# A change to a kernel

A Trainium2 kernel in Tile. Each change is traced through the code before it is run; then its result is given, and at the end why.

## The inputs

From the reference program:

~~~python
D_MODEL = 1024
BATCH = 1
SEQ = 512
DEPTH = 1
CTX_LEN = 256
GRID_W = 64
CHUNK = 128
RET_HEADS = 4
RET_DK = 256
RET_DV = 256
RET_W = RET_HEADS * RET_DK
ML_HEADS = 4
ML_DK = 256
ML_DV = 256
ML_W = ML_HEADS * ML_DK
CONV_W = 3
N_ML_GATES = 4 * ML_HEADS
N_GROUPS = 4
EXP_PER_GROUP = 8
N_EXPERTS = N_GROUPS * EXP_PER_GROUP
TOP_K = 2
D_EXPERT = 512
MOE_BLOCK = 128
DN_ALPHA = (2 * DEPTH) ** 0.25
DN_BETA = (8 * DEPTH) ** -0.25
ROPE_BASE = 10000.0
LN_EPS = 1e-5
NEG_INF = -1e30
IN_SIZES = [RET_W, RET_W, RET_W, RET_W, ML_W, ML_W, ML_W, ML_W, N_ML_GATES, D_MODEL, D_MODEL]
IN_COLS = int(sum(IN_SIZES))
IN_SPLITS = np.cumsum(IN_SIZES)[:-1].tolist()
kernel_name = "hybrid_retention_mlstm_hmoe_dit"
F32 = jnp.float32
_first_inputs = setup_inputs
_narrow_inputs = setup_inputs
~~~

The reference program's inputs, by name, type and shape:

~~~text
x: float32 [1, 512, 1024]
c: float32 [1, 1024]
ctx: float32 [1, 256, 1024]
c_ctx: float32 [1024]
w_ada: float32 [1, 1024, 6144]
b_ada: float32 [1, 6144]
w_in: float32 [1, 1024, 10256]
b_mgate: float32 [1, 16]
ml_conv_w: float32 [1, 3, 2048]
ml_conv_b: float32 [1, 2048]
ret_decay_logit: float32 [1, 2, 4]
w_ret_branch: float32 [1, 1024, 1024]
w_ml_branch: float32 [1, 1024, 1024]
w_out: float32 [1, 1024, 1024]
ln1_g: float32 [1, 1024]
ln1_b: float32 [1, 1024]
w_rg: float32 [1, 1024, 4]
b_rg: float32 [1, 4]
w_re: float32 [1, 1024, 32]
b_re: float32 [1, 32]
w_e1: float32 [1, 32, 1024, 512]
w_e3: float32 [1, 32, 1024, 512]
w_e2: float32 [1, 32, 512, 1024]
ln2_g: float32 [1, 1024]
ln2_b: float32 [1, 1024]
~~~

## The kernel

This version passes the check below. Parts that the changes do not touch are left out, as marked.

~~~python
from contextlib import ExitStack
import numpy as np
import concourse.bass as bass
import concourse.tile as tile
from concourse import mybir
F32 = mybir.dt.float32
F32R = mybir.dt.float32r
BF = mybir.dt.bfloat16
I32 = mybir.dt.int32
AF = mybir.ActivationFunctionType
OP = mybir.AluOpType
AX = mybir.AxisListType
PSUM = bass.MemoryType.PSUM
DRAM = bass.MemoryType.DRAM
P = 128
D = 1024
T = 512
TC = 256
NK = 8
# ... lines 20 to 23 left out
YB = 3
# ... lines 25 to 45 left out
        np.eye(P, dtype=f),
# ... lines 47 to 54 left out
def build(tc, I, out, dbg=None):
    nc = tc.nc
    V, S, G, PE, SP = nc.vector, nc.scalar, nc.gpsimd, nc.tensor, nc.sync
# ... lines 58 to 61 left out
    def f32(t):
        return t.bitcast(F32) if t.dtype == F32R else t
# ... lines 64 to 72 left out
    SP.dma_start(small, I["small"][:, 0:192])
    ident = small[:, 0:128]
    iota = small[:, 128:192]
    w_in = I["w_in"][0]
# ... lines 77 to 81 left out
        V.tensor_scalar(b, v.bitcast(I32), 1, None, op0=OP.logical_shift_right)
# ... lines 83 to 103 left out
        V.tensor_scalar(z, e, 2.0, None, op0=OP.add)
# ... lines 105 to 111 left out
        V.scalar_tensor_tensor(w, w, 1.0, z, op0=OP.add, op1=OP.mult)
        V.tensor_scalar(z, x, 0.0, None, op0=OP.min)
# ... lines 114 to 134 left out
    pj = stg.enter_context(tc.tile_pool(name="pj", bufs=2, space=PSUM))
    pq = ES()
    pac = pq.enter_context(tc.tile_pool(name="pac", bufs=4, space=PSUM))
# ... lines 138 to 167 left out
    ahead = ready.append
# ... lines 169 to 186 left out
    sp0 = st.enter_context(tc.tile_pool(name="s0", bufs=1))
    sw = st.enter_context(tc.tile_pool(name="sw", bufs=2))
    sps = st.enter_context(tc.tile_pool(name="sps", bufs=1, space=PSUM))
    def columns(name, h):
        c = COL[name] + 256 * h
        return w_in[:, c:c + 256]
    crow = sp0.tile([16, P], F32, name="crow")
    SP.dma_start(crow[0:8, :], I["c"][0].rearrange("(j p) -> j p", p=P))
    SP.dma_start(crow[8:16, :], I["c_ctx"].rearrange("(j p) -> j p", p=P))
    xt = {}
    def row_load(i, src):
        t = sw.tile([P, 2, D], F32, tag="xt", name="xt")
        SP.dma_start(t, src.rearrange("(i p) d -> p i d", p=P))
        xt[i], xt[i + 1] = t[:, 0, :], t[:, 1, :]
    row_load(2, I["x"][0, 0:256])
    row_load(4, I["x"][0, 256:512])
    wada, brow, raws = {}, {}, []
    for n in (0, 2, 1, 3):
        wada[n] = sw.tile([P, NK, 512], F32, tag="wada", name="wada", bufs=3)
        SP.dma_start(wada[n], I["w_ada"][0, :, n * 512:(n + 1) * 512].rearrange("(j p) f -> p j f", p=P))
        brow[n] = sw.tile([1, 512], F32, tag="brow", name="brow")
        SP.dma_start(brow[n], I["b_ada"][0:1, n * 512:(n + 1) * 512])
        if n == 2:
            raws = [piece_raw(columns(a, 0)) for a in ("rq", "rk")]
            row_load(0, I["ctx"][0])
    lg0 = modp.tile([P, 8], F32, name="lg0")
    SP.dma_start(lg0, I["ret_decay_logit"][0].rearrange("(o a) b -> o (a b)", o=1).to_broadcast([P, 8]))
    ones32 = sp0.tile([1, 32], F32, name="ones32")
    V.memset(ones32, 1.0)
    cst = sp0.tile([P, NK, 32], F32, name="cst")
    csg = sp0.tile([P, 16], F32, name="csg")
    xs = sp0.tile([P, 6, 2], F32, name="xs")
    rstd = sp0.tile([P, 6], F32, name="rstd")
    xn = sp0.tile([P, NK, 6 * P], F32, name="xn")
    mod = sp0.tile([P, 16, 2], F32, name="mod")
    scp = sp0.tile([P, NK, 2], F32, name="scp")
    def row_norm(tiles):
        for i in tiles:
            bn = sw.tile([P, 2, 6], F32, tag="bn", name="bn")
            for k in range(2):
                V.bn_stats(bn[:, k, :], xt[i][:, k * 512:(k + 1) * 512])
            V.bn_aggr(xs[:, i, :], bn.rearrange("p a b -> p (a b)"))
        a, b = tiles[0], tiles[-1] + 1
        V.tensor_copy(rstd[:, a:b], rsqrt(sw, xs[:, a:b, 1], [P, b - a], EPS, tag=f"rs{b - a}"))
        for i in tiles:
            V.tensor_scalar(xt[i], xt[i], xs[:, i, 0:1], rstd[:, i:i + 1], op0=OP.subtract, op1=OP.mult)
    def row_turn(tiles):
        a, b = tiles[0], tiles[1] + 1
        for j in range(0, NK, 2):
            px = pj.tile([P, 2, 2, P], F32, tag="pj", name="px")
            for jj in range(2):
                for i in range(2):
                    PE.transpose(px[:, jj, i, :], xt[tiles[i]][:, (j + jj) * P:(j + jj + 1) * P], ident)
            S.activation(xn[:, j:j + 2, a * P:b * P], px.rearrange("p j i t -> p j (i t)"), AF.Copy)
    def modulation(n):
        w = wada[n]
        pm = sps.tile([P, 512], F32, tag="pm", name="pm")
        for j in range(NK):
            g = j % 4
            PE.matmul(pm[32 * g:32 * g + 32, :], cst[:, j, :], w[:, j, :], start=(j < 4), stop=(j >= 4 and g > 0))
        PE.matmul(pm[0:32, :], ones32, brow[n], start=False, stop=True)
        part = sw.tile([P, 512], F32, tag="part", name="part")
        S.activation(part, pm, AF.Copy)
        pt = sps.tile([P, 512], F32, tag="pt", name="pt")
        for k in range(4):
            PE.transpose(pt[:, k * P:(k + 1) * P], part[:, k * P:(k + 1) * P], ident)
        V.tensor_reduce(mod[:, 4 * n:4 * n + 4, :], pt.rearrange("p (t g r) -> p t r g", t=4, g=4)[:, :, 0:2, :],
                        axis=AX.X, op=OP.add)
        if n >= 2:
            V.tensor_scalar(scp[:, 4 * n - 8:4 * n - 4, :], mod[:, 4 * n:4 * n + 4, :], 1.0, None, op0=OP.add)
    def modulated(v, js):
        dst, lo, hi = ((u_lat, 256, 768), (u_ctx, 0, 256))[v]
        rest = []
        for j in js:
            uu = sw.tile([P, hi - lo], F32, tag=f"uu{v}", name="uu")
            V.tensor_scalar(uu, xn[:, j, lo:hi], scp[:, j, v:v + 1], mod[:, j, v:v + 1], op0=OP.mult, op1=OP.add)
            S.activation(dst[0][:, j, :], uu, AF.Copy)
            rest.append(lambda j=j, uu=uu: (G if v else V).tensor_sub(dst[1][:, j, :], uu, f32(dst[0][:, j, :])))
            if len(rest) > 1:
                rest.pop(0)()
        rest.pop()()
    first = [[pac.tile([P, T], F32, tag="acc", name="ps_q") for b in range(2)] for a in range(2)]
    EN = mybir.EngineType
    with tc.manual_schedule(engines={EN.PE, EN.DVE, EN.Activation}):
        pc = sps.tile([P, 512], F32, tag="pt", name="pc")[:, 0:16]
        PE.transpose(pc, crow, ident[0:16, 0:16])
        S.activation(csg, pc, AF.Tanh, scale=0.5)
        V.scalar_tensor_tensor(csg, csg, 1.0, pc, op0=OP.add, op1=OP.mult)
        V.tensor_scalar(cs, csg, 0.5, None, op0=OP.mult)
        for v in range(2):
            V.tensor_copy(cst.rearrange("p j (r v) -> p v j r", v=2)[:, v],
# ... lines 278 to 284 stand in the diff
        modulated(0, range(4))
        ws.append(piece_parts(raws[1], True))
        row_norm((0, 1))
        for a in range(2):
            for j in range(4):
                for b in range(2):
                    feat(first[a][b], ws[a], rot_cols(b), u_lat, [j])
                if (a, j) in ((0, 3), (1, 3)):
                    modulation(1 + 2 * a)
        row_turn((0, 1))
        modulated(0, range(4, 8))
        for j in range(4, 8):
            for a in range(2):
                for b in range(2):
                    feat(first[a][b], ws[a], rot_cols(b), u_lat, [j])
        modulated(1, range(NK))
    V.tensor_copy(lg, log_sigmoid(sp0, lg0, [P, 8], tag="lgs"))
    V.tensor_scalar(lgn, lg[:, 4:8], -1.0, None, op0=OP.mult)
    def ml_gates():
        with ES() as es:
            gp = es.enter_context(tc.tile_pool(name="gp", bufs=1, side="right"))
            cum = gp.tile([P, 256], F32, name="cum")
            SP.dma_start(cum, I["small"][:, 384:640])
            graw = gp.tile([P, NK, 16], F32, name="graw")
            SP.dma_start(graw, w_in[:, COL["mg"]:COL["mg"] + 16].rearrange("(j p) f -> p j f", p=P))
            gw = [gp.tile([P, NK, 16], F32R, name=f"gw{s}") for s in range(2)]
            split(gw, graw, lambda a: a)
            bg = gp.tile([16, 1], F32, name="bg")
            SP.dma_start(bg, I["b_mgate"][0].rearrange("(p o) -> p o", o=1))
            rows16 = gp.tile([16, 768], F32, name="rows16")
            ps = pj.tile([16, T], F32, tag="pj", name="ps_gl")
            feat(ps, gw, lambda a: a, u_lat)
            S.activation(rows16[:, 256:768], ps, AF.Identity, bias=bg)
            ps = pj.tile([16, TC], F32, tag="pj", name="ps_gc")
            feat(ps, gw, lambda a: a, u_ctx)
            S.activation(rows16[:, 0:256], ps, AF.Identity, bias=bg)
            yield
            ps = pj.tile([P, 6, 16], F32, tag="pj", name="ps_gt")
# ... lines 323 to 337 left out
            for d in range(2):
                c = slice(4 * d, 4 * d + 4)
                ps = pj.tile([P, 6, 4], F32, tag="pj", name="ps_b")
# ... lines 341 to 346 left out
            for lo, n in ((0, 2), (2, 4)):
                ps = pj.tile([8, n, P], F32, tag="pj", name="ps_a")
# ... lines 349 to 355 left out
            scan = V.tensor_tensor_scan
            scan(MF, A8, zero, 0.0, op0=OP.max, op1=OP.max)
            scan(MB[:, 255::-1], A8[:, 255::-1], zero[:, 0:256], 0.0, op0=OP.max, op1=OP.max)
            V.tensor_copy(MB[:, 768:769], MB[:, 0:1])
            scan(MB[:, 767:255:-1], A8[:, 767:255:-1], zero[:, 0:512], MB[:, 768:769], op0=OP.max, op1=OP.max)
            V.tensor_scalar(neg[0], MF[:, 256:768], -1.0, None, op0=OP.mult)
            V.tensor_scalar(neg[1], MB[:, 257:769], -1.0, None, op0=OP.mult)
            yield
            ps = pj.tile([P, 4, 2, 8], F32, tag="pj", name="ps_m")
            for i in range(4):
                for d in range(2):
                    PE.transpose(ps[:, i, d, :], neg[d][:, i * P:(i + 1) * P], ident[0:8, 0:8])
            for d in range(2):
                c = slice(4 * d, 4 * d + 4)
                V.tensor_sub(emT[:, :, c], ps[:, :, d, c], B[:, 2:6, c])
            S.activation(emT, emT, AF.Exp)
    st.close()
    fp = ES()
    finp = fp.enter_context(tc.tile_pool(name="finp", bufs=1))
    hd = ES()
    qkv = hd.enter_context(tc.tile_pool(name="qkv", bufs=1))
    att = hd.enter_context(tc.tile_pool(name="att", bufs=2))
    pst = hd.enter_context(tc.tile_pool(name="pst", bufs=2, space=PSUM))
    q = [qkv.tile([P, 2, T], F32R, name=f"q{s}") for s in range(2)]
    k = [qkv.tile([P, 2, 768], F32R, name=f"k{s}") for s in range(2)]
    v = [qkv.tile([P, 6, 258], F32R, name=f"v{s}") for s in range(2)]
    G.memset(f32(v[0][:, :, 256:257]), 1.0)
    G.memset(f32(v[0][:, :, 257:258]), 0.0)
    G.memset(f32(v[1][:, :, 256:258]), 0.0)
    def split(dst, src, sl):
        S.activation(sl(dst[0]), src, AF.Copy)
        V.tensor_sub(sl(dst[1]), src, f32(sl(dst[0])))
    def values(name, h):
        w = wcol(name, h)
        for pair in range(3):
            yield
            ps = pj.tile([P, 2, 256], F32, tag="pj", name="ps_v")
            for s in range(2):
                if pair == 0:
                    tok(ps[:, s, :], w, u_ctx, s)
                else:
                    tok(ps[:, s, :], w, u_lat, 2 * pair - 2 + s)
            split(v, ps, lambda a: a[:, 2 * pair:2 * pair + 2, 0:256])
    def gate_tok(name, h, dst, silu):
        w = wcol(name, h)
        for pair in range(2):
            yield
            ps = pj.tile([P, 2, 256], F32, tag="pj", name="ps_g")
            for s in range(2):
                yield
                tok(ps[:, s, :], w, u_lat, 2 * pair + s)
            d = dst[:, 2 * pair:2 * pair + 2, :]
            S.activation(d, ps, AF.Tanh, scale=0.5)
            if silu:
                V.scalar_tensor_tensor(d, d, 1.0, ps, op0=OP.add, op1=OP.mult)
            else:
                V.tensor_scalar(d, d, 1.0, None, op0=OP.add)
    def gate_feat(g, n):
        w = wcol("gr" if g == 0 else "gm", n)
        for c in range(2):
            yield
            ps = pj.tile([P, T], F32, tag="pj", name="ps_t")
            feat(ps, w, lambda a: a[:, c * P:(c + 1) * P], u_lat)
            tg = att.tile([P, T], F32, tag="tg", name="tg")
            S.activation(tg, ps, AF.Tanh, scale=0.5)
            r = 256 * n + c * P
            SP.dma_start(tanh_d[g][r:r + P, :], tg)
    def drain(gen):
        for n, _ in enumerate(gen):
            if n == 2:
                flush()
    def weave(a, b):
        alive = True
        for _ in a:
            if alive:
                alive = next(b, 0) is None
        drain(b)
    def finish(branch, h, qh, hs, gate, eps, silu):
        st_ = att.tile([P, 2, 2], F32, tag="st", name="st")
        for s in range(2):
            bn = att.tile([P, 6], F32, tag="bn", name="bn")
            V.bn_stats(bn, hs[s])
            V.bn_aggr(st_[:, s, :], bn)
        rs = rsqrt(att, st_[:, :, 1], [P, 2], eps, scale=0.5, tag="rs")
        hn = finp.tile([P, 2, 256], F32, tag="hn", name="hn")
        for s in range(2):
            V.tensor_scalar(hn[:, s, :], hs[s], st_[:, s, 0:1], rs[:, s:s + 1], op0=OP.subtract, op1=OP.mult)
        V.tensor_mul(hn, hn, gate[:, 2 * qh:2 * qh + 2, :])
        late.append(lambda: turn(branch, h, qh, hn))
    late = []
    def flush():
        while late:
            late.pop(0)()
    def turn(branch, h, qh, hn):
        pt = pj.tile([P, 2, 256], F32, tag="pj", name="ps_f")
        for c in range(2):
            for s in range(2):
                PE.transpose(pt[:, c, s * P:(s + 1) * P], hn[:, s, c * P:(c + 1) * P], ident)
        rt = finp.tile([P, 2, 256], F32, tag="rt", name="rt")
        S.activation(rt, pt, AF.Copy)
        SP.dma_start(br_d[branch][256 * h:256 * h + 256, 256 * qh:256 * qh + 256].rearrange("(c p) t -> p c t", p=P), rt)
    def scores(kt, qh):
        ps = pst.tile([P, 256], F32, tag="ps_s", name="ps_s")
        for c in range(2):
            mm3(ps, [x[:, c, kt * P:(kt + 1) * P] for x in k], [x[:, c, qh * 256:(qh + 1) * 256] for x in q], c == 0, c == 1)
        return ps
    mrs = ES()
    def mod_rows():
        mw = mrs.enter_context(tc.tile_pool(name="mw", bufs=2, side="right"))
        for n in range(4):
            acc = mw.tile([P, D], F32, tag="macc", name="macc", bufs=1)
            G.memset(acc, 0.0)
            SP.dma_start(acc[0:1, :], I["b_ada"][0:1, (n + 2) * D:(n + 3) * D])
            for j in range(NK):
                w = mw.tile([P, D], F32, tag="mw", name="mw")
                SP.dma_start(w, I["w_ada"][0, j * P:(j + 1) * P, (n + 2) * D:(n + 3) * D])
                S.activation(w, w, AF.Copy, scale=cs[:, j:j + 1])
                G.tensor_add(acc, acc, w)
                yield
            row = mw.tile([1, D], F32, tag="mrow", name="mrow_", bufs=1)
            for c in range(2):
                ps = pj.tile([P, 512], F32, tag="pj", name="ps_m")
                PE.matmul(ps, onesf, acc[:, c * 512:(c + 1) * 512], start=True, stop=True)
                S.activation(row[:, c * 512:(c + 1) * 512], ps[0:1, :], AF.Copy)
            SP.dma_start(mod_d[n:n + 1, :], row)
    rt_s = ES()
    rp = rt_s.enter_context(tc.tile_pool(name="rp", bufs=1))
    r2 = rt_s.enter_context(tc.tile_pool(name="r2", bufs=2))
    trig = rp.tile([P, 2, T], F32, name="trig")
    SP.dma_start(trig, I["trig"].rearrange("p (a t) -> p a t", a=2))
    dpos = rp.tile([P, 1152], F32, name="dpos")
    SP.dma_start(dpos, I["dist"][0])
    dneg = rp.tile([P, 1152], F32, name="dneg")
    SP.dma_start(dneg, I["dist"][1])
    def decay(h):
        e = rp.tile([P, 896 + 640], F32, tag="dec", name="dec")
        t = rp.tile([P, 896], F32, tag="dect", name="dect")
        f, b = lg[:, h:h + 1], lgn[:, h:h + 1]
        S.activation(e[:, 0:896], dpos[:, 0:896], AF.Exp, scale=f)
        S.activation(t, dneg[:, 256:1152], AF.Exp, scale=b)
        G.tensor_mul(e[:, 0:896], e[:, 0:896], t)
        S.activation(e[:, 896:], dpos[:, 512:1152], AF.Exp, scale=f)
        S.activation(t[:, 0:640], dneg[:, 0:640], AF.Exp, scale=b)
        G.tensor_add(e[:, 896:], e[:, 896:], t[:, 0:640])
        return e
    def rotate(dst, off, w, pss=()):
        pss = list(pss)
        for b in range(len(pss), 2):
            yield
            ps = pac.tile([P, T], F32, tag="acc", name="ps_q")
            feat(ps, w, rot_cols(b), u_lat)
            pss.append(ps)
        t1 = r2.tile([P, 2, T], F32, tag="rt1", name="rt1", bufs=1)
        t2 = r2.tile([P, 2, T], F32, tag="rt2", name="rt2", bufs=1)
# ... lines 510 to 515 left out
        split(dst, t1, lambda a: a[:, :, off:off + T])
    def ret_qkv(h, w, dec):
        yield from rotate(q, 0, w, () if h else first[0])
        w = wcol("rk", h, True) if h else ws[1]
        dec.append(decay(h))
        yield from rotate(k, TC, w, () if h else first[1])
        yield
        ps = pj.tile([P, 2, TC], F32, tag="pj", name="ps_k")
# ... lines 524 to 527 left out
    def ret_att(h, dec, gate):
        units = [(qh, kt) for qh in range(2) for kt in range(6)]
        pend = {}
        acc = None
        def front(n):
            qh, kt = units[n]
            ps = scores(kt, qh)
            if kt < 2:
                o = 896 + qh * 256 - kt * P + P
            else:
                o = qh * 256 - (kt - 2) * P + 384
            a = r2.tile([P, 256], F32, tag="a", name="a")
            V.tensor_mul(a, ps, dec[:, o:o + 256])
            hl = [r2.tile([P, 256], F32R, tag=f"a{s}", name=f"a{s}", bufs=3) for s in range(2)]
# ... lines 542 to 546 left out
        for n, (qh, kt) in enumerate(units):
# ... lines 548 to 550 left out
            if n == 8:
                flush()
            if kt == 0:
                acc = pac.tile([P, 2, 256], F32, tag="acc", name="acc")
            hl = pend.pop(n)
            for s in range(2):
                sl = slice(s * P, (s + 1) * P)
                PE.matmul(acc[:, s, :], hl[0][:, sl], v[0][:, kt, 0:256], start=(kt == 0 and s == 0), stop=False)
                PE.matmul(acc[:, s, :], hl[0][:, sl], v[1][:, kt, 0:256], start=False, stop=False)
                PE.matmul(acc[:, s, :], hl[1][:, sl], v[0][:, kt, 0:256], start=False, stop=(kt == 5 and s == 1))
            if kt == 5:
                finish(0, h, qh, [acc[:, 0, :], acc[:, 1, :]], gate, 256.0 * EPS, True)
    nxt = ws[0]
    for h in range(H):
        dec = []
        drain(ret_qkv(h, nxt, dec))
        gate = att.tile([P, 4, 256], F32, tag="gate", name="gate", bufs=1)
# ... lines 568 to 574 left out
        nxt = ready.pop()
        if h == 0:
            mod_step, fill_step = mod_rows(), y_fill()
    drain(mod_step)
    drain(fill_step)
    mrs.close()
    rt_s.close()
    ml_s = ES()
    mp = ml_s.enter_context(tc.tile_pool(name="mp", bufs=1))
    m2 = ml_s.enter_context(tc.tile_pool(name="m2", bufs=2))
    pen = mp.tile([P, 512], F32, name="pen")
    SP.dma_start(pen, I["pen"])
    cw = mp.tile([P, 16, 4], F32, name="cw")
    for j in range(3):
        SP.dma_start(cw[:, :, j:j + 1], I["ml_conv_w"][0, j].rearrange("(f p o) -> p f o", p=P, o=1))
    SP.dma_start(cw[:, :, 3:4], I["ml_conv_b"][0].rearrange("(f p o) -> p f o", p=P, o=1))
    V.tensor_scalar(cw[:, 0:8, :], cw[:, 0:8, :], 0.5, None, op0=OP.mult)
    V.tensor_scalar(cw[:, 8:16, :], cw[:, 8:16, :], 0.5 / 16, None, op0=OP.mult)
    def conv_silu(ps, n, f, dst, c, off):
# ... lines 594 to 599 left out
        V.scalar_tensor_tensor(y, t, 1.0, y, op0=OP.add, op1=OP.mult)
        split(dst, y, lambda a: a[:, c, off:off + n])
    def ml_qkv(h, w):
        for c in range(2):
            yield
            ps = pj.tile([P, T], F32, tag="pj", name="ps_q")
            feat(ps, w, lambda a: a[:, c * P:(c + 1) * P], u_lat)
            conv_silu(ps, T, 2 * h + c, q, c, 0)
        w = wcol("mk", h)
        for c in range(2):
            yield
            ps = pj.tile([P, T], F32, tag="pj", name="ps_k")
            feat(ps, w, lambda a: a[:, c * P:(c + 1) * P], u_lat)
            conv_silu(ps, T, 8 + 2 * h + c, k, c, TC)
        for c in range(2):
            yield
            ps = pj.tile([P, TC], F32, tag="pj", name="ps_k")
            feat(ps, w, lambda a: a[:, c * P:(c + 1) * P], u_ctx)
            conv_silu(ps, TC, 8 + 2 * h + c, k, c, 0)
        yield from values("mv", h)
    def neg_rows(h):
        nm = m2.tile([P, 2, T], F32, tag="nm", name="nm", bufs=1)
        for d in range(2):
            r = 4 * d + h
            ps = pj.tile([P, T], F32, tag="pj", name="ps_n")
# ... lines 625 to 627 left out
    def ml_att(h, nm, gate):
        units = [(qh, kt) for qh in range(2) for kt in range(6)]
        pend = {}
        def span(d, qh, kt):
            if kt < 2:
                return 0, 256, None
            r = kt - 2 - 2 * qh
# ... lines 635 to 641 left out
        def front(n):
            qh, kt = units[n]
            ps = scores(kt, qh)
            res = []
            for d in range(2):
                sp_ = span(d, qh, kt)
                if sp_ is None:
                    res.append(None)
# ... lines 650 to 652 left out
                nmv = nm[:, d, qh * 256 + lo:qh * 256 + hi]
# ... lines 654 to 664 left out
                res.append((hl, lo, hi))
# ... lines 666 to 669 left out
        acc = None
        for n, (qh, kt) in enumerate(units):
# ... lines 672 to 674 left out
            if n == 8:
                flush()
            if kt == 0:
                acc = [[pac.tile([P, 258], F32, tag="acc", name="acc") for s in range(2)] for d in range(2)]
            res = pend.pop(n)
            for d in range(2):
# ... lines 681 to 683 left out
                for s in range(2):
# ... lines 685 to 687 left out
                    last = kt == 2 + 2 * qh + s if d == 0 else kt == 5
                    PE.matmul(acc[d][s], hl[0][:, sl], v[0][:, kt, :], start=(kt == 0), stop=False)
                    PE.matmul(acc[d][s], hl[0][:, sl], v[1][:, kt, :], start=False, stop=False)
                    PE.matmul(acc[d][s], hl[1][:, sl], v[0][:, kt, :], start=False, stop=last)
            if kt == 5:
                hs = []
                for s in range(2):
                    qt = 2 * qh + s
                    rd = m2.tile([P, 2], F32, tag="rd", name="rd")
                    for d in range(2):
                        den = acc[d][s][:, 256:257]
                        V.tensor_scalar(rd[:, d:d + 1], den, -1.0, emT[:, qt, 4 * d + h:4 * d + h + 1],
                                        op0=OP.mult, op1=OP.max)
                        V.tensor_max(rd[:, d:d + 1], den, rd[:, d:d + 1])
                    V.reciprocal(rd, rd)
                    hh = m2.tile([P, 256], F32, tag="hh", name="hh")
                    S.activation(hh, acc[0][s][:, 0:256], AF.Copy, scale=rd[:, 0:1])
                    V.scalar_tensor_tensor(hh, acc[1][s][:, 0:256], rd[:, 1:2], hh, op0=OP.mult, op1=OP.add)
                    hs.append(hh)
                finish(1, h, qh, hs, gate, EPS, False)
    b2 = ES()
    def branch_in(pool, brw, b):
        raw = brw.tile([P, NK, T], F32, tag="brw", name="brw")
        for j in range(0, NK, 2):
            SP.dma_start(raw[:, j:j + 2, :], br_d[b][j * P:(j + 2) * P, :].rearrange("(j p) t -> p j t", p=P))
        hl = [pool.tile([P, NK, T], F32R, name=f"b{b}{s}") for s in range(2)]
        for j in range(NK):
            split(hl, raw[:, j, :], lambda a: a[:, j, :])
        return hl
    for h in range(H):
        nm = neg_rows(h)
        drain(ml_qkv(h, nxt))
        gate = att.tile([P, 4, 256], F32, tag="gate", name="gate", bufs=1)
        def fill(h=h, gate=gate):
            yield from gate_tok("mo", h, gate, False)
            yield from gate_feat(1, h)
            if h + 1 < H:
                ahead(wcol("mq", h + 1))
                return
            w = piece(I["w_ret_branch"][0, :, 0:256])
            us.close()
            rpool = b2.enter_context(tc.tile_pool(name="rpool", bufs=1, side="right", reuse_waits="tile"))
            brw = b2.enter_context(tc.tile_pool(name="brw", bufs=1, side="right", reuse_waits="tile"))
            ahead((w, branch_in(rpool, brw, 0), brw))
        weave(ml_att(h, nm, gate), fill())
        nxt = ready.pop()
    ml_s.close()
    hd.close()
    pq.close()
    if dbg is not None and "br0" in dbg:
        for g in range(2):
            SP.dma_start(dbg[f"tanh{g}"], tanh_d[g])
# ... lines 740 to 745 left out
    def branch(b, hl, wname, w=None):
        for n in range(4):
            w = w if w and n == 0 else piece(I[wname][0, :, 256 * n:256 * n + 256])
            if b == 1:
                w_out(n)
            for c in range(2):
# ... lines 752 to 754 left out
                ps = pj.tile([P, T], F32, tag="pj", name="ps_b")
                feat(ps, w, lambda a: a[:, c * P:(c + 1) * P], hl)
                if b == 0:
                    V.scalar_tensor_tensor(y1[:, f, :], tg, 1.0, ps, op0=OP.add, op1=OP.mult)
                    if f == 1:
                        flush()
# ... lines 761 to 764 left out
    w, rhl, brw = nxt
    branch(0, rhl, "w_ret_branch", w)
# ... lines 767 to 774 left out
    def w_out(n):
        c = slice(256 * n, 256 * n + 256)
        raw = rawp.tile([P, NK, 256], F32, tag="raw", name="raw")
        SP.dma_start(raw, I["w_out"][0, :, c].rearrange("(j p) f -> p j f", p=P))
# ... lines 779 to 781 left out
        G.tensor_mul(raw, raw, g1.rearrange("p (o f) -> p o f", o=1).to_broadcast([P, NK, 256]))
        for k_ in range(0, NK, 2):
            split(wo, raw[:, k_:k_ + 2, :], lambda a: a[:, k_:k_ + 2, c])
    branch(1, mhl, "w_ml_branch")
# ... lines 786 to 793 left out
    def ring_slots(n, side, stack):
        pool = stack.enter_context(tc.tile_pool(name=f"ring{len(slots)}", bufs=1, side=side, reuse_waits="tile"))
# ... lines 796 to 798 left out
    def load(n):
# ... lines 800 to 803 left out
        if m < 2:
            t = pool.tile([P, NK, FE], F32, tag=tag, name=f"w{m}")
            SP.dma_start(t, I[("w_e1", "w_e3")[m]][0, e].rearrange("(p j) f -> p j f", j=NK))
        else:
            t = pool.tile([P, 4, D], F32, tag=tag, name="w2")
            SP.dma_start(t, I["w_e2"][0, e].rearrange("(j p) f -> p j f", p=P))
        W.setdefault(e, []).append(t)
# ... lines 811 to 820 left out
    l1g = rows(bc, "l1g", I["ln1_g"][0])
    l1b = rows(bc, "l1b", I["ln1_b"][0])
    wr = bc.tile([P, NK, 36], F32, name="wr")
    SP.dma_start(wr[:, :, 0:4], I["w_rg"][0].rearrange("(p j) e -> p j e", j=NK))
    SP.dma_start(wr[:, :, 4:36], I["w_re"][0].rearrange("(p j) e -> p j e", j=NK))
    rb = bc.tile([P, 36], F32, name="rb")
    SP.dma_start(rb[:, 0:4], I["b_rg"][0:1, :].to_broadcast([P, 4]))
    SP.dma_start(rb[:, 4:36], I["b_re"][0:1, :].to_broadcast([P, 32]))
    rc = bc.tile([P, 192], F32, name="rc")
    SP.dma_start(rc, I["small"][:, 192:384])
# ... lines 831 to 846 left out
    SP.dma_start(eoff, I["small"][:, 320:352])
# ... lines 848 to 855 left out
    V.tensor_scalar(sc2, sc2, 1.0, None, op0=OP.add)
    def rsqrt1(var, eps):
        v = p2.tile([P, 1], F32, tag="rnv", name="rs_v")
        V.tensor_scalar(v, var, eps, None, op0=OP.add)
# ... lines 860 to 897 left out
    for a, src in enumerate((I["ln1_g"][0], I["ln1_b"][0], mod_d[1], mod_d[2])):
# ... lines 899 to 903 left out
    for hf in range(2):
        js = slice(4 * hf, 4 * hf + 4)
        R = p2.tile([P, D], F32, tag="up", name="R")[:, 0:576].rearrange("p (j a e) -> p j a e", j=4, a=4)
        G.tensor_mul(R[:, :, 3, :], wr[:, js, :], each(2, js))
        G.tensor_mul(R[:, :, 2, :], wr[:, js, :], each(3, js))
        G.tensor_mul(R[:, :, 0, :], R[:, :, 2, :], each(1, js))
        G.tensor_mul(wr[:, js, :], R[:, :, 2, :], each(0, js))
# ... lines 911 to 921 left out
        V.reduce_max(m, src, axis=AX.X)
# ... lines 923 to 928 left out
        V.reduce_max(mx, c, axis=AX.X)
# ... lines 930 to 987 left out
    for i in range(4):
        SP.dma_start(xrs[i], I["x"][0, i * P:(i + 1) * P, :])
    for n in range(RING[0]):
        load(n)
    def affine(z, st, dst, gain, bias, by=lambda a: a):
        mv, rs = st
        V.scalar_tensor_tensor(by(dst), z, mv[:, 0:1], by(gain), op0=OP.subtract, op1=OP.mult)
        V.scalar_tensor_tensor(dst, dst, rs, bias, op0=OP.mult, op1=OP.add)
    def affine_a(z, st, dst, gain, bias, by=lambda a: a, eng=G):
# ... lines 997 to 999 left out
        S.activation(by(dst), z, AF.Identity, bias=nb, scale=rs)
        G.tensor_mul(dst, dst, gain)
        eng.tensor_add(dst, dst, bias)
# ... lines 1003 to 1029 left out
    def turn(i):
        zj = xrs[i].rearrange("p (q j) -> p j q", j=NK)
        for b in range(2):
            ps = pr.tile([P, 512], F32, tag="ps_t", name="ps_t", bufs=2)
            for j in range(4):
                PE.transpose(ps[:, j * P:(j + 1) * P], zj[:, 4 * b + j, :], ident)
            ZT[i, b] = ps
# ... lines 1037 to 1054 left out
    def logits_b(i, dst):
        m2, r2 = TWO[i]
        V.scalar_tensor_tensor(LT[i], C[:, 2, :], m2[:, 0:1], LT[i], op0=OP.mult, op1=OP.add)
        yield
        V.scalar_tensor_tensor(dst, LT[i], r2, C[:, 3, :], op0=OP.mult, op1=OP.add)
# ... lines 1060 to 1077 left out
    with tc.manual_schedule(engines={EN.PE, EN.DVE, EN.Activation, EN.Pool}):
# ... lines 1079 to 1083 left out
        def weave(i):
            product(i, 0, range(3))
            turn(i - 1)
# ... lines 1087 to 1106 left out
        part_1(0, G)
# ... lines 1108 to 1112 left out
        part_2(0, G)
# ... lines 1114 to 1124 left out
        part_1(1, G)
# ... lines 1126 to 1131 left out
        part_2(1, G)
# ... lines 1133 to 1137 left out
        part_1(2, G)
# ... lines 1139 to 1143 left out
        turn(3)
# ... lines 1145 to 1149 left out
        part_2(2, G)
# ... lines 1151 to 1162 left out
        part_1(3, G, hi)
        part_2(3, G, hi)
# ... lines 1165 to 1175 left out
    V.tensor_scalar(nblk, cnt, 31, None, op0=OP.add)
    V.tensor_scalar(nblk, nblk, 5, None, op0=OP.logical_shift_right)
    ov = p2.tile([P, NE], F32, tag="ov", name="ov", bufs=1)
    V.tensor_scalar(ov, nblk, -2.0, 0.0, op0=OP.add, op1=OP.max)
    V.scalar_tensor_tensor(ov, ov, 0.5, ov, op0=OP.is_gt, op1=OP.add)
    nil = p2.tile([P, NE], F32, tag="nil", name="nil", bufs=1)
    V.memset(nil, 0.0)
    V.tensor_tensor_scan(obase, ov, nil, 0.0, op0=OP.add, op1=OP.add)
# ... lines 1184 to 1191 left out
    mr = mo.enter_context(tc.tile_pool(name="mr", bufs=2, side="right", reuse_waits="tile"))
    mb = mo.enter_context(tc.tile_pool(name="mb", bufs=2, reuse_waits="tile"))
    m1p = mo.enter_context(tc.tile_pool(name="m1p", bufs=1, reuse_waits="tile"))
    ring_slots(RING[2], "left", mo)
    hps = mo.enter_context(tc.tile_pool(name="hps", bufs=2, space=PSUM))
    tps = mo.enter_context(tc.tile_pool(name="tps", bufs=1, space=PSUM))
    yps = mo.enter_context(tc.tile_pool(name="yps", bufs=1, space=PSUM))
# ... lines 1199 to 1214 left out
    def slots_in(xg, n, GN):
        xT = mb.tile([P, NK, 64], F32, tag="xT", name="xT")
        step = 4 if GN == 2 else 2
        for j in range(0, NK, step):
            V.tensor_copy(xT[:, j:j + step, :], xg[j // step][:, :, n, :])
        return xT
    def stored(o):
        for q_ in scat:
            tc.declare_no_dep(o.ins, q_.ins, reason="each slot has its own rows")
        scat.append(o)
# ... lines 1225 to 1230 left out
    def turned(h):
        pt = tps.tile([P, 512], F32, tag="tp", name="ps_ht")[:, 0:P].rearrange("p (c s) -> p c s", c=2)
        for c in range(2):
            PE.transpose(pt[:, c, :], h[:, c * P:(c + 1) * P], ident[0:64, 0:64])
        hT = mb.tile([P, 2, 64], F32, tag="hT", name="hT")
        S.activation(hT, pt, AF.Copy)
        return hT
    def hidden(xT, w):
        hs = []
        for b in range(2):
            c = slice(256 * b, 256 * b + 256)
            ps = hps.tile([P, 512], F32, tag="ph", name="ps_h")
            for kt in range(NK):
                if b == 1 and kt == 4:
                    hs[0] = turned(hs[0])
                PE.matmul(ps[0:64, 0:256], xT[:, kt, :], w[0][:, kt, c], start=(kt == 0), stop=(kt == NK - 1))
                PE.matmul(ps[64:128, 0:256], xT[:, kt, :], w[1][:, kt, c], start=(kt == 0), stop=(kt == NK - 1))
            hs.append(swiglu(ps))
        return hs
    def output(hs, w2, yt):
        py = yps.tile([P, 512], F32, tag="py", name="ps_y")
        for b in range(2):
            hT = turned(hs[b]) if b else hs[0]
            for kt in range(2 * b, 2 * b + 2):
                for a in range(2):
                    PE.matmul(py[64 * a:64 * a + 64, :], hT[:, kt - 2 * b, :], w2[:, kt, 512 * a:512 * a + 512],
                              start=(kt == 0), stop=(kt == 3))
        V.tensor_mul(yt, py, g2)
    def hidden_q(xo, b, w):
        ps = hps.tile([P, 512], F32, tag="ph", name="ps_h")
        for kt in range(NK):
            o = P * (kt % 4) + 32 * b
            x = xo[kt // 4][:, o:o + 32]
# ... lines 1264 to 1267 left out
    def output_q(h, w2, yq, row):
        hT = turned(h)
        py = yps.tile([P, 512], F32, tag="py", name="ps_y")
        for kt in range(4):
            for a in range(4):
                PE.matmul(py[32 * a:32 * a + 32, 0:256], hT[:, kt % 2, 32 * (kt // 2):32 * (kt // 2) + 32],
                          w2[:, kt, 256 * a:256 * a + 256], start=(kt == 0), stop=(kt == 3))
        V.tensor_mul(yq, py[:, 0:256], g2q)
        for a in range(4):
            stored(G.dma_start(y_d[row, 256 * a:256 * a + 256], yq[32 * a:32 * a + 32, :]))
    def more():
        sb = m1p.tile([P, 4, P], BF, tag="sb", name="osb")
        for b in range(2):
            V.tensor_tensor(sb[:, :, 64 * b:64 * b + 64], iota.rearrange("p (o s) -> p o s", o=1).to_broadcast([P, 4, 64]),
                            rme[:, :, b:b + 1].to_broadcast([P, 4, 64]), op=OP.is_equal)
        oxs = []
        for c in range(2):
            ps = hps.tile([P, 512], F32, tag="ph", name="ps_or")
            for i in range(4):
                for s_ in range(3):
                    PE.matmul(ps, sb[:, i, :], u2[s_][:, i, 512 * c:512 * c + 512],
                              start=(i == 0 and s_ == 0), stop=(i == 3 and s_ == 2))
            ox = mr.tile([P, 512], F32, tag="ox", name="ox")
            S.activation(ox, ps, AF.Copy)
            oxs.append(ox)
        return oxs
    def more_in(oxs):
        xo = []
        for c in range(2):
            px = yps.tile([P, 512], F32, tag="py", name="ps_ox")
            for j in range(4):
                PE.transpose(px[:, j * P:(j + 1) * P], oxs[c][:, j * P:(j + 1) * P], ident)
            xo.append(mr.tile([P, 512], F32, tag="xo", name="xo"))
            (V.tensor_copy if c else S.copy)(xo[c], px)
        return xo
    def part(w, xo, b, yq, row):
        h = hidden_q(xo, b, w)
        return lambda: output_q(h, w[2], yq[:, b, :], row)
    def several(e, w, n, xT, yt, yq):
        for b in range(2):
            V.tensor_scalar(rme[:, :, b:b + 1], rm[:, :, e:e + 1], -64.0 * (b + 1), None, op0=OP.add)
        base = nc.values_load(orow[0:1, e:e + 1], min_val=64 * NE, max_val=64 * NE + 1024)
        def row(b):
            return bass.ds(base + 32 * b, 32)
        oxs = more()
        hs = hidden(xT, w)
        xo = more_in(oxs)
        q0 = part(w, xo, 0, yq, row(0))
        output(hs, w[2], yt)
        q0()
        with tc.If(n > 3):
            q1 = part(w, xo, 1, yq, row(1))
            q2 = part(w, xo, 2, yq, row(2))
            q1()
            q2()
        with tc.If(n > 5):
            part(w, xo, 3, yq, row(3))()
        with tc.If(n > 6):
            V.tensor_scalar(rme, rme, -64.0, None, op0=OP.add)
            with tc.For_i(6, n, 2) as i:
                V.tensor_scalar(rme, rme, -64.0, None, op0=OP.add)
                xo = more_in(more())
                for b in range(2):
                    part(w, xo, b, yq, bass.ds(base + i * 32 + (32 * b - 64), 32))()
    early = sum(RING) - 3
    for n in range(RING[0], early):
        load(n)
    for b in range(2):
        SP.dma_start(g2[64 * b:64 * b + 64, :], mod_d[3, 512 * b:512 * b + 512].rearrange("(o d) -> o d", o=1).to_broadcast([64, 512]))
    for b in range(4):
# ... lines 1338 to 1356 left out
    with tc.manual_schedule(engines={EN.PE}):
        for e in range(NE):
            w = W.pop(e)
# ... lines 1360 to 1362 left out
            yt = mr.tile([P, 512], F32, tag="yt", name="yt", bufs=YB)
            yq = mr.tile([P, 4, 256], F32, tag="yq", name="yq")
            xT = xnext
# ... lines 1366 to 1371 left out
            with tc.If(n < 3) as one:
                output(hidden(xT, w), w[2], yt)
            with one.Else():
                several(e, w, n, xT, yt, yq)
            for m in range(3):
                load(3 * e + m + sum(RING))
            for a in range(2):
                stored(SP.dma_start(y_d[e * 64:e * 64 + 64, 512 * a:512 * a + 512], yt[64 * a:64 * a + 64, :]))
# ... lines 1380 to 1385 left out
    for a, name in enumerate(("ln2_g", "ln2_b")):
        SP.dma_start(l2[:, a, :], I[name][0:1, :].to_broadcast([P, D]))
# ... lines 1388 to 1393 left out
    for i in range(4):
        for k in range(2):
            G.indirect_dma_start(out=ys[k][:, i, :], out_offset=None, in_=y_d,
# ... lines 1397 to 1399 left out
    for i in range(4):
        banks = ((gps, "g0"), (gps, "g1")), ((gps, "g2"), (gps, "g3")), ((hps, "ph"), (hps, "ph")), ((yps, "py"), (tps, "tp"))
        zs.append([pool.tile([P, 512], F32, tag=tag, name="ps_z") for pool, tag in banks[i]])
# ... lines 1403 to 1431 left out
    def finish_row(i):
        for c in range(2):
# ... lines 1434 to 1437 left out
            G.tensor_add(z, z, l2[:, 1, h])
            SP.dma_start(out[i * P:(i + 1) * P, h], z)
    for i in range(4):
        run(total(i))
        if i in (1, 2):
            run(finish_row(i - 1))
    run(finish_row(2))
    mo.close()
    root.close()
_INS = ["x", "c", "ctx", "c_ctx", "w_ada", "b_ada", "w_in", "b_mgate", "ml_conv_w", "ml_conv_b", "ret_decay_logit",
        "w_ret_branch", "w_ml_branch", "w_out", "ln1_g", "ln1_b", "w_rg", "b_rg", "w_re", "b_re",
        "w_e1", "w_e3", "w_e2", "ln2_g", "ln2_b"]
def kernel(**inputs):
    import concourse.bacc as bacc
    from concourse.bass_utils import run_bass_kernel_spmd
    nc = bacc.Bacc("TRN2", target_bir_lowering=False, num_devices=1)
    arrays, aps = {}, {}
    for name, a in [(n, inputs[n]) for n in _INS] + list(constants().items()):
        a = np.ascontiguousarray(a)
        arrays[f"in_{name}_dram"] = a
        aps[name] = nc.dram_tensor(f"in_{name}_dram", a.shape, mybir.dt.from_np(a.dtype), kind="ExternalInput").ap()
    out = nc.dram_tensor("out_0_dram", (T, D), F32, kind="ExternalOutput").ap()
    with tile.TileContext(nc) as tc:
        build(tc, aps, out)
    r = run_bass_kernel_spmd(nc, [arrays], core_ids=[0])
    return np.asarray(r.results[0]["out_0_dram"]).reshape(1, T, D)
~~~

## The check

Each version is built for the chip and then run in the instruction-level simulator with its race detector on. The run must end, and the outputs must be finite and agree with the reference within bounds. A version can fail by a data race, a semaphore race, a deadlock, NaN or inf, wrong values, a read of memory that it has not written, or a refusal by the build. The simulator fills memory that was never written with NaN and refuses most reads of bytes that still belong to an earlier tile. Tile gives a tile its slot at its first write; tiles of one tag take their slots in the order in which the code first writes them, while other ready work may be reordered; a deadlock over slots is found when the kernel is built. The race detector takes semaphore waits and drains, with what follows from them, as order. Queue order serves between TensorE's matmuls and transposes, except in the row-tile case below; on another engine it does not order a compute instruction's write after an earlier compute instruction's read, whatever the distance. It also counts as data races, when nothing orders them, two engines on one PSUM bank and 32-partition quadrant, reads included; two matmuls from different row tiles of one tiling mode into one bank and quadrant; and two Pool instructions in which different Q7 cores both read or both write the same 16 partitions, the cores being counted from each operand's start partition. A wait on an engine's compute instruction covers its earlier compute instructions. Most reads of SBUF or PSUM bytes last written under another tensor's name are refused, padding included.

## Change 1, to the kernel above

~~~diff
--- before.py
+++ after.py
@@ -278,7 +278,6 @@
                           cs[:, 8 * v:8 * v + 8].rearrange("p (j o) -> p j o", o=1).to_broadcast([P, NK, 16]))
         row_norm((2, 3, 4, 5))
         modulation(0)
-        row_turn((2, 3))
         row_turn((4, 5))
         ws = [piece_parts(raws[0], True)]
         modulation(2)
~~~

### Trace

1. The diff has one hunk. It removes `row_turn((2, 3))` between `modulation(0)` and `row_turn((4, 5))`. The call touched four `px` tiles of tag "pj" (pool `pj`, 2 PSUM slots), PE transposes of `xt[2]` and `xt[3]`, and ScalarE copies into `xn[:, j:j+2, 256:512]`.

2. What the removed call wrote. With `tiles = (2, 3)`, `a, b = tiles[0], tiles[1] + 1` gives a=2, b=4, so the destination is `xn[:, j:j + 2, 256:512]` for j = 0, 2, 4, 6. All eight j planes of columns 256..511 come from this call.

3. Other writers of `xn`. The printed calls are `row_turn((4, 5))`, with a=4, b=6, columns 512..767, and `row_turn((0, 1))`, with a=0, b=2, columns 0..255. `xn = sp0.tile([P, NK, 6 * P], F32, name="xn")` gets no memset in the printed lines after its allocation. The diff context shows the surroundings of the removed line: `row_norm((2, 3, 4, 5))`, `modulation(0)`, `row_turn((4, 5))`, `ws = [...]`, `modulation(2)`. Of the span 278 to 284, the hunk shows all: its context begins at 278 with the `cs[...]` continuation, and 279 to 284 are `row_norm`, `modulation(0)`, the two turns, `ws` and `modulation(2)`. After them stands `modulated(0, range(4))`. No other writer fits there.

4. Readers of columns 256..511. `modulated(0, range(4))` picks `(u_lat, 256, 768)`. For j=0 it runs `V.tensor_scalar(uu, xn[:, j, lo:hi], scp[:, j, v:v + 1], mod[:, j, v:v + 1], ...)`, reading `xn[:, 0, 256:768]`. The first 256 of these columns are unwritten, the last 256 come from `row_turn((4, 5))`. A middle trip j=3 and the last trip j=7 (in `modulated(0, range(4, 8))`) read the same way. `modulated(1, ...)` reads 0..255, which stays written.

5. Does the build object first? A tile that is partly written has its slot at its first write, here the copy from `row_turn((4, 5))` at j=0. The `V.tensor_scalar` follows it in code, so the tile has a slot and the read depends on the overlapping write. Within one tile, a region without a writer gives no dependency to wait for, so no deadlock cycle arises from it.

6. Does the loss of four `px` tiles upset slot order on tag "pj"? Each remaining `px` has its own transposes and its own ScalarE copy as reader. The later allocations `row_turn((4, 5))` then `row_turn((0, 1))` stay in code order. No wait in the printed text names a removed tile, since Tile derives them. The suspicion of a deadlock under `manual_schedule` closes: removing a producer and its reader together leaves no instruction that waits on them.

7. The tag "xt" with 2 buffers. `row_load(2)`, `row_load(4)` and `row_load(0)` use three tiles in two slots. The third load reuses the slot of `xt[2], xt[3]`. Its release formerly waited for the transposes of `row_turn((2, 3))`. Now the last accessors are the `V.tensor_scalar(xt[i], xt[i], ...)` lines of `row_norm((2, 3, 4, 5))`. That still frees the slot, earlier than before, and the DMA waits on VectorE. No race or deadlock follows.

8. What bytes does the unwritten part hold? `sp0` is opened as a new pool; the bytes under `xn[:, :, 256:512]` were either never written, which gives NaN, or last written under another tensor's name, which is refused. Could the read of NaN be counted as a NaN result rather than as an unwritten read? The check has both rules: "a read of memory that it has not written" fails, and the simulator fills such memory with NaN. In either form the first instruction concerned is the `tensor_scalar` of j=0, whose operand itself is unwritten memory. The NaN is met at the read, before it could reach `u_lat`, the projections or `out`. The cause is memory never written.

9. Other places. `modulation(0)` and `modulation(2)` use tags "pm", "pt", "part", untouched. PE order in the printed block stays sound: `row_turn((4, 5))` reads `xt[4]` and `xt[5]` normalised by `row_norm`. Space and operand shapes do not change, so no build refusal arises from size.

10. Weighing. The only fault is certain on every schedule: `xn[:, j, 256:512]` has no writer for any j, and `modulated(0, range(4))` reads it at j=0. No race or deadlock precedes it. The forecast is a failure by reading memory that was never written, with the propagated NaN as the weaker alternative label.

Verdict before the run: it reads memory that it has not written, or goes out of bounds (chance of passing: 1 in 100).

### Result

The version read memory that it had not written, or went out of bounds.

~~~text
RuntimeError: Attempt to read data for sbuf tensor xn_149 (id: 39) accessed memory that's partially uninitialized
~~~

## Why change 1 failed

Another version passed the same check. Against the failing version (the hunks that bear on the fault; 12 others are left out):

~~~diff
--- before.py
+++ after.py
@@ -276,7 +276,9 @@
         for v in range(2):
             V.tensor_copy(cst.rearrange("p j (r v) -> p v j r", v=2)[:, v],
                           cs[:, 8 * v:8 * v + 8].rearrange("p (j o) -> p j o", o=1).to_broadcast([P, NK, 16]))
-        row_norm((2, 3, 4, 5))
+        row_norm((2, 3))
+        row_norm((4, 5))
+        row_turn((2, 3))
         modulation(0)
         row_turn((4, 5))
         ws = [piece_parts(raws[0], True)]
~~~

`row_turn((2, 3))` was the only printed writer of `xn[:, j:j + 2, 256:512]`: with `tiles = (2, 3)`, `a * P:b * P` is 256 to 512, for j = 0, 2, 4, 6. The remaining calls, `row_turn((4, 5))` and `row_turn((0, 1))`, write columns 512 to 767 and 0 to 255. `xn = sp0.tile([P, NK, 6 * P], F32, name="xn")` has no memset.

`modulated(0, range(4))` takes `(u_lat, 256, 768)` and reads `xn[:, j, lo:hi]`. Of those 512 columns, 256 have no writer, hence "partially uninitialized" for `xn_149`. The message names the tensor, not the instruction. The likely first reader is the `V.tensor_scalar` of j = 0.

The rule comes from the check: a version can fail by a read of memory that it has not written.

The passing version has `row_turn((2, 3))` again, now ahead of `modulation(0)`. That writes the missing columns, so it cures the fault. Splitting `row_norm` beside it is not what removes the fault.

The result on a chip would be wrong too, though this was not run. By the code, the normalised rows of `I["x"][0, 0:256]` never enter `xn`, so `u_lat` for tokens 0 to 255 would be built from whatever bytes SBUF held.

The trace in hindsight. The forecast was right. Steps 2 to 4 decided it: the missing writer, the two surviving column ranges and the read of 256 to 767 all recount correctly. Step 3 also holds in placing the whole span after `cs[...]` inside the hunk's context, so no left-out line hides a writer there.

One phrase is false. Step 8 says "whose operand itself is unwritten memory"; 256 of the operand's 512 columns were written by `row_turn((4, 5))`, as step 4 counted and as "partially" in the message confirms.

The result settles step 8's doubt between an unwritten read and a NaN: the read itself was refused. It also shows that neither the build nor a deadlock stopped the version first, as steps 5 and 6 expected.

To carry over. When a change removes one call of a helper that fills a slice of a shared tile, work out the slice from the call's arguments, then check that the remaining calls still cover every column that a later reader takes.
